# A change to a kernel

A Trainium2 kernel in Tile for eight cores. Each change is traced through the code before it is run; then its result is given, and at the end why.

## The reference

~~~python
import math
import jax, jax.numpy as jnp
from jax import lax
import numpy as np
D_MODEL = 1024
BATCH = 1
SEQ = 512
DEPTH = 2
D_MIX = D_MODEL
D_CONV = D_MIX // 2
CONV_WIDTH = 31
CONV_PAD = CONV_WIDTH // 2
HEAD_DIM = 64
N_Q_HEADS = (D_MIX - D_CONV) // HEAD_DIM
N_KV_HEADS = 2
GQA_GROUP = N_Q_HEADS // N_KV_HEADS
D_ATTN = N_Q_HEADS * HEAD_DIM
D_KV = N_KV_HEADS * HEAD_DIM
D_IN = 2 * D_CONV + D_ATTN + 2 * D_KV
WINDOW = 128
BLOCK = 128
D_FF = 2816
EPS = 1e-6
kernel_name = "hybrid_conformer_conv_swa_alibi_macaron"
def alibi_slopes(n_heads):
    return np.asarray([2.0 ** (-8.0 * (h + 1) / n_heads) for h in range(n_heads)], dtype=np.float32)
def rmsnorm(x, g):
    xf = x.astype(jnp.float32)
    y = xf * lax.rsqrt(jnp.mean(xf * xf, axis=-1, keepdims=True) + EPS)
    return (y * g.astype(jnp.float32)).astype(x.dtype)
def layernorm(x, g, b):
    xf = x.astype(jnp.float32)
    mu = jnp.mean(xf, axis=-1, keepdims=True)
    var = jnp.mean(jnp.square(xf - mu), axis=-1, keepdims=True)
    y = (xf - mu) * lax.rsqrt(var + EPS)
    return (y * g.astype(jnp.float32) + b.astype(jnp.float32)).astype(x.dtype)
def swiglu(x, w_gate, w_up, w_down):
    return (jax.nn.silu(x @ w_gate) * (x @ w_up)) @ w_down
def conformer_conv(u, conv_w, conv_b, ln_g, ln_b):
    a, gate = jnp.split(u, 2, axis=-1)
    h = a * jax.nn.sigmoid(gate)
    h = lax.conv_general_dilated(
        h, conv_w[:, None, :].astype(h.dtype),
        window_strides=(1,), padding=[(CONV_PAD, CONV_PAD)],
        dimension_numbers=("NWC", "WIO", "NWC"),
        feature_group_count=D_CONV) + conv_b
    h = layernorm(h, ln_g, ln_b)
    return jax.nn.silu(h)
def windowed_gqa_sink(q, k, v, sink):
    B, S, _ = q.shape
    nb = S // BLOCK
    q = q.reshape(B, nb, BLOCK, N_KV_HEADS, GQA_GROUP, HEAD_DIM)
    pad = ((0, 0), (WINDOW, WINDOW), (0, 0))
    kp = jnp.pad(k, pad).reshape(B, nb + 2, BLOCK, N_KV_HEADS, HEAD_DIM)
    vp = jnp.pad(v, pad).reshape(B, nb + 2, BLOCK, N_KV_HEADS, HEAD_DIM)
    kb = jnp.concatenate([kp[:, 0:nb], kp[:, 1:nb + 1], kp[:, 2:nb + 2]], axis=2)
    vb = jnp.concatenate([vp[:, 0:nb], vp[:, 1:nb + 1], vp[:, 2:nb + 2]], axis=2)
    scale = 1.0 / math.sqrt(HEAD_DIM)
    scores = jnp.einsum("bnqkgd,bnskd->bnkgqs", q, kb).astype(jnp.float32) * scale
    dist = (jnp.arange(BLOCK)[:, None] + BLOCK) - jnp.arange(3 * BLOCK)[None, :]
    key_pos = jnp.arange(nb)[:, None] * BLOCK - BLOCK + jnp.arange(3 * BLOCK)[None, :]
    valid = (jnp.abs(dist) <= WINDOW)[None] & ((key_pos >= 0) & (key_pos < S))[:, None, :]
    slopes = jnp.asarray(alibi_slopes(N_Q_HEADS)).reshape(N_KV_HEADS, GQA_GROUP)
    bias = -slopes[:, :, None, None] * jnp.abs(dist).astype(jnp.float32)
    scores = jnp.where(valid[None, :, None, None], scores + bias[None, None], -jnp.inf)
    sink_b = sink.astype(jnp.float32).reshape(N_KV_HEADS, GQA_GROUP)[None, None, :, :, None, None]
    m = jnp.maximum(jnp.max(scores, axis=-1, keepdims=True), sink_b)
    p = jnp.exp(scores - m)
    denom = jnp.sum(p, axis=-1, keepdims=True) + jnp.exp(sink_b - m)
    o = jnp.einsum("bnkgqs,bnskd->bnqkgd", (p / denom).astype(v.dtype), vb)
    return o.reshape(B, S, D_ATTN)
def setup_float32(seed: int = 0) -> dict:
    key = jax.random.key(0)
    ks = jax.random.split(key, 24)
    f32 = jnp.float32
    def nrm(k, shape, scale):
        return jax.random.normal(k, shape, f32) * scale
    def gain(k, shape):
        return 1.0 + 0.02 * jax.random.normal(k, shape, f32)
    return {
        "x": jax.random.normal(ks[0], (BATCH, SEQ, D_MODEL), f32),
        "ffn1_norm": gain(ks[1], (DEPTH, D_MODEL)),
        "ffn1_w_gate": nrm(ks[2], (DEPTH, D_MODEL, D_FF), D_MODEL ** -0.5),
        "ffn1_w_up": nrm(ks[3], (DEPTH, D_MODEL, D_FF), D_MODEL ** -0.5),
        "ffn1_w_down": nrm(ks[4], (DEPTH, D_FF, D_MODEL), D_FF ** -0.5),
        "mix_norm": gain(ks[5], (DEPTH, D_MODEL)),
        "w_in": nrm(ks[6], (DEPTH, D_MODEL, D_IN), D_MODEL ** -0.5),
        "conv_w": nrm(ks[7], (DEPTH, CONV_WIDTH, D_CONV), CONV_WIDTH ** -0.5),
        "conv_b": nrm(ks[8], (DEPTH, D_CONV), 0.01),
        "conv_ln_g": gain(ks[9], (DEPTH, D_CONV)),
        "conv_ln_b": nrm(ks[10], (DEPTH, D_CONV), 0.01),
        "attn_sink": nrm(ks[11], (DEPTH, N_Q_HEADS), 0.5),
        "out_norm_conv": gain(ks[12], (DEPTH, D_CONV)),
        "out_norm_attn": gain(ks[13], (DEPTH, D_ATTN)),
        "w_out": nrm(ks[14], (DEPTH, D_MIX, D_MODEL), D_MIX ** -0.5),
        "ffn2_norm": gain(ks[15], (DEPTH, D_MODEL)),
        "ffn2_w_gate": nrm(ks[16], (DEPTH, D_MODEL, D_FF), D_MODEL ** -0.5),
        "ffn2_w_up": nrm(ks[17], (DEPTH, D_MODEL, D_FF), D_MODEL ** -0.5),
        "ffn2_w_down": nrm(ks[18], (DEPTH, D_FF, D_MODEL), D_FF ** -0.5),
        "final_norm": gain(ks[19], (D_MODEL,)),
    }
def reference_float32(x, ffn1_norm, ffn1_w_gate, ffn1_w_up, ffn1_w_down, mix_norm, w_in,
              conv_w, conv_b, conv_ln_g, conv_ln_b, attn_sink, out_norm_conv,
              out_norm_attn, w_out, ffn2_norm, ffn2_w_gate, ffn2_w_up, ffn2_w_down,
              final_norm):
    c0 = 2 * D_CONV
    c1 = c0 + D_ATTN
    c2 = c1 + D_KV
    for l in range(DEPTH):
        x = x + 0.5 * swiglu(rmsnorm(x, ffn1_norm[l]), ffn1_w_gate[l], ffn1_w_up[l], ffn1_w_down[l])
        h = rmsnorm(x, mix_norm[l])
        u = h @ w_in[l]
        y_conv = conformer_conv(u[..., :c0], conv_w[l], conv_b[l], conv_ln_g[l], conv_ln_b[l])
        y_attn = windowed_gqa_sink(u[..., c0:c1], u[..., c1:c2], u[..., c2:], attn_sink[l])
        y = jnp.concatenate([rmsnorm(y_conv, out_norm_conv[l]),
                             rmsnorm(y_attn, out_norm_attn[l])], axis=-1)
        x = x + y @ w_out[l]
        x = x + 0.5 * swiglu(rmsnorm(x, ffn2_norm[l]), ffn2_w_gate[l], ffn2_w_up[l], ffn2_w_down[l])
    return rmsnorm(x, final_norm)
_drawn_inputs = setup_float32
def setup_float32(seed=0):
    import zlib
    import numpy as np
    out = dict(_drawn_inputs(seed))
    spreads = {}
    factors = {'ffn1_norm': 4.496,
     'conv_b': 3.895,
     'conv_ln_g': 12.707,
     'conv_ln_b': 27.69,
     'out_norm_conv': 18.704,
     'out_norm_attn': 16.702,
     'ffn2_norm': 7.03,
     'final_norm': 8.002}
    for name, (base, spread) in spreads.items():
        noise = np.random.default_rng([zlib.crc32(name.encode()), seed]).standard_normal(out[name].shape)
        drawn = base * np.exp(spread * noise) if base else spread * noise
        out[name] = __import__('jax').numpy.asarray(drawn.astype(out[name].dtype))
    for name, factor in factors.items():
        out[name] = (out[name] * factor).astype(out[name].dtype)
    return out
def setup_inputs():
    return {k: jnp.asarray(v).astype(jnp.bfloat16) for k, v in setup_float32(0).items()}
def reference(**inputs):
    out = reference_float32(**{k: v.astype(jnp.float32) for k, v in inputs.items()})
    return jax.tree.map(lambda v: v.astype(jnp.bfloat16), out)
~~~

## The kernel

This version passes the check below. Parts that the changes do not touch are left out, as marked.

~~~python
import concourse.bass as bass
from concourse import mybir
BF = mybir.dt.bfloat16
F32 = mybir.dt.float32
I32 = mybir.dt.int32
ALU = mybir.AluOpType
ACTF = mybir.ActivationFunctionType
AX = mybir.AxisListType
D = 1024
SEQ = 512
NL = 2
C = 128
NC = 4
FF = 352
MT = [(0, 128), (128, 128), (256, 96)]
EPS = 1e-6
ALL = ("core_a", "core_b", "hbm")
def input_shard_spec():
    return {
        "ffn1_w_gate": (None, None, ALL),
        "ffn1_w_up": (None, None, ALL),
        "ffn1_w_down": (None, ALL, None),
# ... lines 23 to 31 left out
        "attn_sink": (None, ALL),
        "out_norm_conv": (None, ALL),
        "out_norm_attn": (None, ALL),
        "w_out": (None, None, ALL),
    }
class Event:
    def __init__(self):
        self.t = None
class Plan:
    def __init__(self):
        self.free = {}
        self.dma = 0.0
        self.recent = []
        self.begin = 1.6
        self.units = list(range(8))
        self.live = []
        self.now = 0.0
        self.seq = 0
    def find(self, k):
        return self.units[0] if self.units else None
    def grab(self, k):
        return self.units.pop(0)
    def give(self, key):
        self.units.append(key)
    def spawn(self, gen, prio, t=None):
        self.seq += 1
        item = [self.now if t is None else t, prio, self.seq, gen, None, None]
        self.live.append(item)
        self.step(item)
    def step(self, item, value=None):
        keep = self.now
        self.now = item[0]
        try:
            item[4] = item[3].send(value)
        except StopIteration:
            self.live.remove(item)
        self.now = keep
    def start(self, item):
        kind, a, b = item[4]
        if kind == "W":
            if a.t is None:
                return None
            return max(item[0], a.t)
        if kind == "A":
            if self.find(a) is None:
                return None
            return item[0]
        if item[5] is None or item[5] == a and a != "V":
            lag = 0.0
        else:
            lag = 0.27 if a == "PE" else (0.2 if item[5] == "PE" else 0.13)
        return max(item[0] + lag, self.free.get(a, 0.0))
    def keep_warm(self, t):
        f = self.free.get("PE", self.begin)
        n = int((t - f - 0.15) / FILL)
        if n <= 0 or not self.units:
            return
        for _ in range(n):
            self.filler(self.units[0])
        self.recent.append((f, f + n * FILL))
    def run(self):
        while self.live:
            best = None
            for item in self.live:
                t = self.start(item)
                if t is None:
                    continue
                key = (t if item[4][0] == "E" else t - 1e-3, item[1], item[2])
                if best is None or key < best[0]:
                    best = (key, item, t)
            assert best is not None, [i[4] for i in self.live]
            t0 = best[2]
            pick = best
            for item in self.live:
                t = self.start(item)
                if t is not None and item[4][0] == "E" and best[1][4][0] == "E" and item[4][1] == best[1][4][1] and t <= t0 + 0.1:
                    key = (item[1], t, item[2])
                    if key < (pick[1][1], pick[2], pick[1][2]):
                        pick = (None, item, t)
            item, t = pick[1], pick[2]
            value = None
            kind, a, b = item[4]
            if kind == "E" and a == "PE":
                self.keep_warm(t)
                busy = sum(min(y, t) - max(x, t - 3.4) for x, y in self.recent if y > t - 3.4)
                if busy < 1.25:
                    b = b * 1.55
                self.recent = [r for r in self.recent if r[1] > t - 3.4] + [(t, t + b)]
            if kind == "E":
                self.free[a] = t + b
                item[0] = t + b
                item[5] = a
            elif kind == "A":
                value = self.grab(a)
                item[0] = t
                item[5] = None
            else:
                item[0] = t
                if kind == "W":
                    item[5] = None
            self.step(item, value)
def PE(us):
    return ("E", "PE", us)
def DV(cols, k=0.00104):
    return ("E", "V", 0.065 + cols * k)
def AC(cols):
    return ("E", "A", 0.09 + cols * 0.00084)
def PL(cols):
    return ("E", "P", 0.36 + cols * 0.15)
def wait(ev):
    return ("W", ev, None)
def take(res):
    return ("A", res, None)
MM = 0.068
FILL = 0.22
PRIO = {k: 10 + i for i, k in enumerate(("1_0_01", "1_0_2", "1_0_3", "2_0_0", "2_0_1", "2_0_23", "1_1_01", "1_1_2", "1_1_3",
                                         "2_1_2", "2_1_3", "2_1_0", "2_1_1"))}
BUFS = {"hT": 3, "rb": 4, "gsc": 3, "fth": 3, "guq": 3, "cv": 3, "mx": 3, "pbx": 2, "rr": 3}
ALIAS = {"xg": "pbx", "wps": "rr", "srow": "row", "lnrow": "row", "ssr": "row", "sq0": "of", "junk": "of"}
SIZE = {"row": 2048, "of": 2048, "pbx": 4096, "hT": 1536, "gsc": 2048, "rr": 2048, "wps": 2048, "t1": 2048, "t2": 1024, "xsend": 512,
        "sq": 512, "xsf": 512}
class Kernel:
    def __init__(self, tc, ins, outs, pool, work, psum):
        self.tc, self.nc, self.ins, self.out = tc, tc.nc, ins, outs[0]
        self.pool, self.work, self.psum = pool, work, psum
        self.sem_i = 0
        self.loads = []
        self.held = []
        self.banks = [psum.tile([128, 512], F32, name=f"bank{i}", tag=f"bank{i}", bufs=1) for i in range(8)]
        self.plan = Plan()
        self.plan.filler = self.filler
    def rsq(self, out, t):
        self.nc.gpsimd.tensor_tensor(out, t, self.mhalf[:t.shape[0], :].to_broadcast(list(t.shape)), ALU.pow)
    def filler(self, key):
        self.nc.tensor.matmul(self.banks[key][:, 0:384], self.warm[:, 0:128], self.warm[:], start=True, stop=True)
    def P(self, shape, dt, name):
        return self.pool.tile(shape, dt, name=name)
    def W(self, shape, dt, tag, bufs=None):
        name, tag = tag, ALIAS.get(tag, tag)
        size = 2 if dt == BF else 4
        n = 1
        for d in shape[1:]:
            n *= d
        full = SIZE.get(tag)
        if full is None:
            full = 1024 if n >= 128 and dt == F32 and shape[1] != 384 else n * size
        t = self.work.tile([128, full // size], dt, name=name, tag=tag, bufs=bufs or BUFS.get(tag, 2))
        t = t[:shape[0], 0:n]
        if len(shape) == 3:
            t = t.rearrange("p (a b) -> p a b", a=shape[1])
        elif len(shape) == 4:
            t = t.rearrange("p (a b c) -> p a b c", a=shape[1], b=shape[2])
        return t
    def pget(self, shape, dt):
        n = 1
        for d in shape[1:]:
            n *= d
        size = n * (2 if dt == BF else 4)
        key = yield ("A", None, None)
        t = self.banks[key][:, 0:(size + 3) // 4]
        t = t[:shape[0]]
        if dt == BF:
            t = t.bitcast(BF)
        if len(shape) == 3:
            t = t.rearrange("p (a b) -> p a b", a=shape[1])
        self.held.append((t, key))
        return t
    def drop(self, t):
        for i, (o, key) in enumerate(self.held):
            if o is t:
                del self.held[i]
                self.plan.give(key)
                return
        raise KeyError
    def send(self, out_ap, in_ap, dur, ev=None, **kw):
        yield ("E", "P", 0.05)
        s = self.cc.sems[self.sem_i]
        self.sem_i += 1
        inc = self.cc.remote_dma_broadcast_einops(out_ap, in_ap, remote_sem=s, **kw)
        self.cc.wait_inc(s, inc, acquire=[out_ap])
        p = self.plan
        p.dma = max(p.dma, p.now + 0.5) + dur
        if ev is not None:
            ev.t = max(p.dma + 0.35, p.now + 1.9)
    def load(self, out, in_):
        i = self.nc.sync.dma_start(out=out, in_=in_)
        if len(self.loads) >= self.lag:
            self.tc.add_manual_dep(i.ins, self.loads[-self.lag].ins.name, mybir.DependencyInfo(mybir.DependencyClass.Sync, mybir.DependencyReason.DATA), reason="pace")
        self.loads.append(i)
    def load_ffn(self, l, n, first=False):
        nc, ins = self.nc, self.ins
        if n == 1 and l == 1:
            wg, wu, wd = self.w10
        elif n == 2:
            wg, wu, wd = (self.w20, self.w21)[l]
        else:
            wg = self.P([128, 8, FF], BF, f"wg{n}_{l}")
            wu = self.P([128, 8, FF], BF, f"wu{n}_{l}")
            wd = self.P([128, 3, D], BF, f"wd{n}_{l}")
        g = ins[f"ffn{n}_w_gate"][l].rearrange("(k p) f -> p k f", p=128)
        u = ins[f"ffn{n}_w_up"][l].rearrange("(k p) f -> p k f", p=128)
        d = ins[f"ffn{n}_w_down"][l]
        ld = nc.sync.dma_start if first else self.load
        parts = []
        for q in range(2):
            s = slice(q * 4, q * 4 + 4)
            parts.append((wg[:, s, :], g[:, s, :]))
            parts.append((wu[:, s, :], u[:, s, :]))
        parts.append((wd[:, 0:1, :], d[0:128].rearrange("(k p) f -> p k f", p=128)))
        parts.append((wd[:, 1:2, :], d[128:256].rearrange("(k p) f -> p k f", p=128)))
        parts.append((wd[0:96, 2, :], d[256:352]))
        if first:
            return (wg, wu, wd), parts
        for o, i in parts:
            self.load(o, i)
        return wg, wu, wd
    def load_mix(self, l):
        nc, ins, pid = self.nc, self.ins, self.pid
        if l == 0:
            win = self.P([128, 8, 320], BF, f"win_{l}")
            wo = self.P([128, 8, 128], BF, f"wo_{l}")
        else:
            win, wo = self.wm[0]
        w = ins["w_in"][l].rearrange("(k p) c -> p k c", p=128)
        kv = self.kv
        offs = [pid * 64, pid * 64 + 512, pid * 64 + 1024, kv * 64 + 1536, kv * 64 + 1664]
        for i, o in enumerate(offs):
            self.load(win[:, :, i * 64:(i + 1) * 64], w[:, :, bass.ds(o, 64)])
        v = ins["w_out"][l].rearrange("(a r p) c -> a p r c", a=2, p=64)
        self.load(wo[0:64], v[0])
        self.load(wo[64:128], v[1])
# ... lines 263 to 320 left out
    def load_params(self):
        nc, ins, pid = self.nc, self.ins, self.pid
        par = self.par
        for i, (src, lo, n) in enumerate(((ins["mix_norm"], 0, 128), (ins["ffn2_norm"], 0, 128),
                                          (ins["ffn1_norm"][:, bass.ds(pid * 128, 128)], 0, 128), (ins["conv_b"], 0, 64),
                                          (ins["conv_ln_g"], 0, 64), (ins["conv_ln_b"], 0, 64),
                                          (ins["out_norm_conv"], 0, 64), (ins["out_norm_attn"], 64, 64))):
            nc.sync.dma_start(out=par[2 * i:2 * i + 2, lo:lo + n], in_=src[:, :])
        nc.sync.dma_start(out=self.cw[:, :, 0, :], in_=ins["conv_w"][:, 0:16].rearrange("l i c -> i l c"))
        nc.sync.dma_start(out=self.cw[0:15, :, 1, :], in_=ins["conv_w"][:, 16:31].rearrange("l i c -> i l c"))
# ... lines 331 to 386 left out
    def rms_col(self, p, n, tag):
        v = self.W([128, n], F32, f"{tag}{n}", 4)
        yield DV(n)
        self.nc.vector.tensor_copy(v, p)
        self.drop(p)
        w = self.W([128, n], BF, f"{tag}b{n}", 4)
        yield PL(n)
        self.rsq(w, v)
        return w
    def bcast(self, out, y, n=128):
        self.nc.tensor.matmul(out, y.to_broadcast([128, n]), (self.identf if y.dtype == F32 else self.ident)[:], start=True, stop=True)
# ... lines 398 to 426 left out
    def rms_task(self, st, g, ev, prio, cols=False):
        out = [None, None, Event(), Event(), Event()]
        self.plan.spawn(self.rms(st, g, ev, out, cols), prio)
        return out
# ... lines 431 to 438 left out
        def lx(t, eng):
            eng.dma_start(out=xt[t], in_=x[t * 128:(t + 1) * 128])
        def lp(i, eng):
            eng.dma_start(out=parts[i][0], in_=parts[i][1])
# ... lines 443 to 473 left out
        def square():
            sq = self.W([128, D], BF, "sq0", 2)
            yield AC(1024)
            nc.scalar.activation(sq, xt[t], ACTF.Square, scale=1.0 / 32, accum_out=self.ss[:, t:t + 1])
            done.t = self.plan.now
# ... lines 479 to 508 left out
    def pr(self, bufs, g):
        t0, n = g
        return bufs[t0 // 256][:, :, t0 % 256:t0 % 256 + n]
# ... lines 512 to 522 left out
        def tanh():
            yield AC(n)
            nc.scalar.activation(th[:M], gs[:M, 0, :], ACTF.Tanh, scale=0.5)
            ready.t = self.plan.now
# ... lines 527 to 536 left out
    def ffn(self, w, xgs, g, rout, prio, arrive, last):
# ... lines 538 to 542 left out
        left, done = [], Event()
        for m, (o, M) in enumerate(MT):
            p = (yield from self.pget([128, 2, n], F32))
            for j, ww in enumerate((wg, wu)):
                yield PE(8 * MM * n / 128)
                for k in range(8):
# ... lines 549 to 558 left out
        def ev(oo, p):
            if oo % 2 == 0 or n == 256:
                yield AC(512)
                nc.scalar.copy(pb[:, per * oo:per * oo + per, :], p[:])
            else:
                yield DV(256)
                nc.vector.tensor_copy(pb[:, 4:6, :], p[:, 0:2])
                yield AC(256)
                nc.scalar.copy(pb[:, 6:8, :], p[:, 2:4])
            self.drop(p)
            state.append(oo)
            if len(state) == 8 // per:
                out.t = self.plan.now
        for oo in range(8 // per):
            p = (yield from self.pget([128, per, n], F32))
            for i in range(per):
                o = per * oo + i
                yield PE(3 * MM * n / 128)
                for m, (_, M) in enumerate(MT):
                    nc.tensor.matmul(p[:, i, :], wd[:M, m, o * 128:(o + 1) * 128], hT[:M, m, :], start=m == 0, stop=m == 2)
            self.plan.spawn(ev(oo, p), prio)
        yield wait(out)
        yield from self.send(self.pr(self.R, g), pb, 0.73 * n / 128, arrive, rearrange="R p S f -> S p R f")
    def reduce(self, g, ev):
        nc = self.nc
        t0, n = g
        yield wait(ev)
        R, x = self.pr(self.R, g), self.x[:, t0:t0 + n]
        t1 = self.W([128, 4, n], BF, "t1")
        yield DV(4 * n, 0.00053)
        nc.vector.tensor_add(t1, R[:, 0:4, :], R[:, 4:8, :])
        t2 = self.W([128, 2, n], BF, "t2")
        yield DV(2 * n, 0.00053)
        nc.vector.tensor_add(t2, t1[:, 0:2, :], t1[:, 2:4, :])
        t3 = self.W([128, n], F32, "t3")
        yield DV(n)
        nc.vector.tensor_add(t3, t2[:, 0, :], t2[:, 1, :])
        yield DV(n)
        nc.vector.scalar_tensor_tensor(x, t3, 0.25, x, ALU.mult, ALU.add)
    def gather(self, g, gain, l, xgs, st, ev, evs, prio):
        nc = self.nc
        t0, n = g
        x = self.x[:, t0:t0 + n]
        sq = self.W([128, n], BF, "sq")
        xs = self.W([128, n], BF, "xsend")
        def stat():
            yield DV(n)
            nc.vector.tensor_mul(sq, x, x)
            p = (yield from self.pget([1, n], F32))
            yield PE(MM * n / 128 + 0.05)
            nc.tensor.matmul(p, self.ones[:], sq, start=True, stop=True)
            sr = self.W([1, n], F32, "srow")
            yield AC(n)
            nc.scalar.copy(sr, p)
            self.drop(p)
            yield from self.send(st[0:8, t0:t0 + n], sr, 0.03, evs, repeat="R p f -> S (R p) f")
        yield ("E", "V", 0.0)
        self.plan.spawn(stat(), prio)
        yield AC(n)
        nc.scalar.activation(xs, x, ACTF.Copy, scale=gain[:, l:l + 1])
        yield from self.send(self.pr(xgs, g), xs, 0.73 * n / 128, ev, repeat="R p f -> S p R f")
    def win(self, l, g, ev, rout, done, prio):
        nc = self.nc
        t0, n = g
        k2 = n // C
        yield wait(ev)
        win, xg = self.wm[l][0], self.pr(self.xgA, g)
        sl = slice(t0, t0 + n)
        p = (yield from self.pget([128, 2, n], F32))
        for j in range(2):
            yield PE(8 * MM * n / 128)
            for k in range(8):
                nc.tensor.matmul(p[:, j, :], win[:, k, j * 128:(j + 1) * 128], xg[:, k, :], start=k == 0, stop=k == 7)
        v = (yield from self.pget([128, k2, 64], F32))
        yield PE(8 * 0.033 * k2)
        for i in range(k2):
            for k in range(8):
                nc.tensor.matmul(v[:, i, :], xg[:, k, i * C:(i + 1) * C], win[:, k, 256:320], start=k == 0, stop=k == 7)
        ps = self.W([128, 2, n], F32, "wps")
        yield AC(2 * n)
        nc.scalar.copy(ps, p)
        self.drop(p)
        p = ps
        yield wait(rout[2])
        rb = rout[0]
        gt = self.W([64, n], F32, "gt")
        yield DV(n)
        nc.vector.tensor_mul(gt, p[64:128, 0, :], rb[64:128])
        ar = self.W([64, n], F32, "ar")
        yield ("E", "V", 0.0)
        self.plan.spawn(self.win_gate(l, g, gt, ar, done, prio), prio)
        yield DV(n)
        nc.vector.tensor_mul(ar, p[0:64, 0, :], rb[0:64])
        yield DV(n)
        nc.vector.scalar_tensor_tensor(self.qT[:, sl], p[0:64, 1, :], 0.125, rb[0:64], ALU.mult, ALU.mult)
        yield DV(n)
        nc.vector.tensor_mul(self.kT[:, sl], p[64:128, 1, :], rb[64:128])
        self.drop(rb)
        yield wait(rout[4])
        y = rout[1]
        for i in range(k2):
            yield AC(64)
            nc.scalar.activation(self.v[:, t0 // C + i, :], v[:, i, :], ACTF.Copy, scale=y[:, i:i + 1])
        self.drop(v)
        done[1].t = self.plan.now
    def win_gate(self, l, g, gt, ar, done, prio):
        nc = self.nc
        t0, n = g
        yield AC(n)
        nc.scalar.activation(gt, gt, ACTF.Tanh, scale=0.5)
        z = 1 if t0 == 0 else 0
        yield ("E", "V", 0.02)
        yield DV(n)
        nc.vector.scalar_tensor_tensor(self.h2[0:64, 15 + t0:15 + t0 + n], gt, 1.0, ar, ALU.add, ALU.mult)
        yield DV(n)
        nc.vector.scalar_tensor_tensor(self.h2[64:128, t0 - 1 + z:t0 - 1 + n], gt[:, z:], 1.0, ar[:, z:], ALU.add, ALU.mult)
        done[0].t = self.plan.now
    def conv(self, l, g, ev, arrive):
        nc = self.nc
        t0, n = g
        yield wait(ev)
        p = (yield from self.pget([64, n], F32))
        cd = self.cd[l]
        yield PE(16 * MM * n / 128)
        for i in range(16):
            nc.tensor.matmul(p[:], cd[:, i, :], self.h2[:, i + t0:i + t0 + n], start=i == 0, stop=i == 15)
        cq = self.W([64, 2, n], BF, "cv")
        cv = cq[:, 0, :]
        yield DV(n)
        nc.vector.tensor_scalar(cv, p[:], self.cb[0:64, l:l + 1], None, ALU.add)
        sq = cq[:, 1, :]
        yield AC(n)
        nc.scalar.activation(sq, p[:], ACTF.Square, bias=self.cb[0:64, l:l + 1])
        self.drop(p)
        s = (yield from self.pget([2, n], F32))
        yield PE(0.15 * n / 128)
        nc.tensor.matmul(s, self.selc[:, 0:2], cv, start=True, stop=False)
        nc.tensor.matmul(s, self.selc[:, 2:4], sq, start=False, stop=True)
        sr = self.W([2, n], F32, "lnrow")
        yield AC(n)
        nc.scalar.copy(sr, s)
        self.drop(s)
        self.cv[t0] = cv
        yield from self.send(self.lnst[0:16, t0:t0 + n], sr, 0.05, arrive, repeat="R p f -> S (R p) f")
    def attn(self, l, b, yt, ysq, off, ev, done):
        nc = self.nc
        lo, hi = max(b - 1, 0), min(b + 2, NC)
        n = (hi - lo) * C
        bo = (lo - (b - 1)) * C
        yield wait(ev)
        s = (yield from self.pget([128, 384], F32))
        yield PE(2 * MM * n / 128)
        nc.tensor.matmul(s[:, :n], self.ident[:], self.bias[:, bo:bo + n], start=True, stop=False)
        nc.tensor.matmul(s[:, :n], self.qT[:, b * C:(b + 1) * C], self.kT[:, lo * C:hi * C], start=False, stop=True)
        mx = self.W([128, 1], F32, "mx")
        yield DV(n)
        nc.vector.tensor_reduce(mx, s[:, :n], AX.X, ALU.max)
        nm = self.W([128, 1], F32, "nm")
        sk = self.sink[:, l:l + 1]
        yield DV(60)
        nc.vector.tensor_scalar(nm, mx, sk, -1.0, ALU.max, ALU.mult)
        pe = self.W([128, 384], BF, "pe")
        sm = self.W([128, 1], F32, "sm")
        yield AC(n + 60)
        nc.scalar.activation(pe[:, :n], s[:, :n], ACTF.Exp, bias=nm, accum_out=sm)
        self.drop(s)
        es = self.W([128, 1], F32, "es")
        yield AC(60)
        nc.scalar.activation(es, sk, ACTF.Exp, bias=nm)
        dn = self.W([128, 1], F32, "dn")
        yield DV(60)
        nc.vector.tensor_add(dn, sm, es)
        rc = self.W([128, 1], F32, "rc")
        yield DV(1)
        nc.vector.reciprocal(rc, dn)
        pn = self.W([128, 384], BF, "pn")
        yield DV(n, 0.0004)
        nc.vector.tensor_scalar(pn[:, :n], pe[:, :n], rc, None, ALU.mult)
        pt = (yield from self.pget([128, 3, C], BF))
        yield PE(MM * n / 128)
        for i in range(hi - lo):
            nc.tensor.transpose(pt[:, i, :], pn[:, i * C:(i + 1) * C], self.ident[:])
        pT = self.W([128, 3, C], BF, "pT")
        yield AC(n)
        nc.scalar.copy(pT[:, :hi - lo, :], pt[:, :hi - lo, :])
        self.drop(pt)
        po = (yield from self.pget([128, C], F32))
        yield PE(MM * n / 128)
        for i in range(hi - lo):
            nc.tensor.matmul(po[64:128], self.v[:, lo + i, :], pT[:, i, :], start=i == 0, stop=i == hi - lo - 1)
        yield AC(C)
        nc.scalar.activation(yt[64:128, off:off + C], po[64:128], ACTF.Copy, scale=self.ona[64:128, l:l + 1])
        yield AC(C)
        nc.scalar.activation(ysq[64:128, off:off + C], po[64:128], ACTF.Square)
        self.drop(po)
        done.t = self.plan.now
    def conv2(self, l, g, yt, ysq, ev, attn_done, arrY, arrS, prio):
        nc = self.nc
        t0, n = g
        k = n // C
        st = self.lnst
        yield wait(ev)
        q = (yield from self.pget([128, 2, k], F32))
        yield PE(0.15 * k)
        for i in range(k):
            nc.tensor.matmul(q[:, :, i], st[:, t0 + i * C:t0 + (i + 1) * C], self.lsel[:], start=True, stop=True)
        m = self.W([128, 2, k], F32, f"lnm{k}")
        yield DV(2)
        nc.vector.tensor_copy(m, q)
        self.drop(q)
        m2 = self.W([128, k], F32, f"lnm2{k}")
        yield DV(2)
        nc.vector.tensor_mul(m2, m[:, 0, :], m[:, 0, :])
        ve = self.W([128, k], F32, f"lnve{k}")
        yield DV(2)
        nc.vector.tensor_sub(ve, m[:, 1, :], m2)
        yield DV(1)
        nc.vector.tensor_scalar(ve, ve, EPS, None, ALU.max)
        vb = self.W([128, k], BF, f"lnvb{k}")
        powed = Event()
        def power():
            yield PL(k)
            self.rsq(vb, ve)
            powed.t = self.plan.now
        yield ("E", "V", 0.0)
        self.plan.spawn(power(), prio)
        pm = (yield from self.pget([64, n], F32))
        yield PE(0.25 * k)
        for i in range(k):
            self.bcast(pm[:, i * C:(i + 1) * C], m[:, 0, i:i + 1], 64)
        z1 = self.W([64, n], F32, "z1")
        yield DV(n)
        nc.vector.tensor_sub(z1, self.cv[t0], pm)
        self.drop(pm)
        yield wait(powed)
        pr = (yield from self.pget([64, n], F32))
        yield PE(0.08 * k)
        for i in range(k):
            self.bcast(pr[:, i * C:(i + 1) * C], vb[:, i:i + 1], 64)
        yield DV(n)
        nc.vector.tensor_mul(z1, z1, pr)
        self.drop(pr)
        th = self.W([64, n], F32, "lth")
        thd = Event()
        def tanh():
            yield AC(n)
            nc.scalar.activation(th, z1, ACTF.Tanh, scale=self.lng[0:64, l:l + 1], bias=self.lnb[0:64, l:l + 1])
            thd.t = self.plan.now
        yield ("E", "V", 0.0)
        self.plan.spawn(tanh(), prio)
        zz = self.W([64, n], F32, "zz")
        yield DV(n)
        nc.vector.tensor_scalar(zz, z1, self.lng[0:64, l:l + 1], self.lnb[0:64, l:l + 1], ALU.mult, ALU.add)
        yield wait(thd)
        yield DV(n)
        nc.vector.scalar_tensor_tensor(th, th, 1.0, zz, ALU.add, ALU.mult)
        for a in attn_done:
            yield wait(a)
        def stat():
            yield AC(n)
            nc.scalar.activation(ysq[0:64, :], th, ACTF.Square)
            s = (yield from self.pget([2, n], F32))
            yield PE(MM * n / 128 + 0.05)
            nc.tensor.matmul(s, self.sel2b[:], ysq, start=True, stop=True)
            sr = self.W([2, n], F32, "ssr")
            yield AC(n)
            nc.scalar.copy(sr, s)
            self.drop(s)
            yield from self.send(self.yst[0:16, t0:t0 + n], sr, 0.03, arrS, repeat="R p f -> S (R p) f")
        self.plan.spawn(stat(), prio)
        yield DV(n)
        nc.vector.tensor_scalar(yt[0:64, :], th, self.onc[0:64, l:l + 1], None, ALU.mult)
        yield from self.send(self.pr(self.Y, g), yt, 0.73 * n / 128, arrY, repeat="R p f -> S p R f")
    def wout(self, l, g, arrY, arrS, ev, evs, prio, last):
        nc = self.nc
# ... lines 834 to 892 left out
    def last_down(self, wd, hT, g, arrive):
# ... lines 894 to 897 left out
        def ev(f, p):
            if f == 0:
                yield AC(512)
                nc.scalar.copy(pb[:, 0:512], p[:])
            else:
                yield DV(512)
                nc.vector.tensor_copy(pb[:, 512:], p[:])
            self.drop(p)
            left.append(f)
            if len(left) == 2:
                out.t = self.plan.now
        for f in range(2):
            p = (yield from self.pget([128, 512], F32))
            yield PE(12 * MM)
            for m, (_, M) in enumerate(MT):
                nc.tensor.matmul(p[:], hT[:M, m, :], wd[:M, m, f * 512:(f + 1) * 512], start=m == 0, stop=m == 2)
            self.plan.spawn(ev(f, p), 10)
        yield wait(out)
        self.pre[c].t = self.plan.now
        yield from self.send(self.Rf[c], pb, 0.73, arrive, rearrange="R (S p) f -> S (R p) f")
    def last_x(self, g):
        t0, n = g
        k = n // C
        xs = self.W([128, 8, k, 16], BF, "xsf")
        yield AC(n)
        self.nc.scalar.copy(xs, self.x[:, t0:t0 + n].rearrange("p (k s q) -> p s k q", k=k, s=8))
        yield from self.send(self.Xr[:, :, t0 // C:t0 // C + k, :], xs, 0.1 * k, None, rearrange="R p S k q -> S p R k q")
# ... lines 925 to 934 left out
        def square(f):
            yield AC(512)
            nc.scalar.activation(junk, pf[f][:], ACTF.Square, scale=0.25, accum_out=ss[:, f:f + 1])
            mark()
        def gain(f):
            fs = slice(f * 512, (f + 1) * 512)
            yield DV(512)
            nc.vector.tensor_mul(xg[:, fs], pf[f][:], self.gfin[0:16, fs])
            mark()
        def mark():
            left.append(0)
            if len(left) == 4:
                both.t = self.plan.now
# ... lines 948 to 972 left out
        def right():
            yield AC(512)
            nc.scalar.activation(of[:, 512:], xg[:, 512:], ACTF.Copy, scale=y)
            sent.t = self.plan.now
# ... lines 977 to 981 left out
        yield from self.send(self.O[c], of, 0.73, None, repeat="R p f -> S (R p) f")
        nc.sync.dma_start(out=self.out[0, c * C:(c + 1) * C, :], in_=self.O[c])
    def run(self):
# ... lines 985 to 1006 left out
        self.w20 = (self.P([128, 8, FF], BF, "wg2_0"), self.P([128, 8, FF], BF, "wu2_0"), self.P([128, 3, D], BF, "wd2_0"))
        xt, self.g8, xo, w10 = self.start_loads()
        self.setup()
        self.load_params()
        shared = [t[:] for t in (*self.xgA, *self.xgB, *self.xgC, *self.R, *self.Y, self.yst, self.lnst, self.stA, self.stB,
                                 self.Xr)]
        with tc.collective(replica_groups=[list(range(8))], shared_outs=shared, sems=90) as cc:
            self.cc = cc
            self.w10 = w10
            self.wm = [None, None]
            w1, w2 = [w10, None], [None, None]
            ET = mybir.EngineType
            with tc.manual_schedule(engines={ET.PE, ET.Activation, ET.DVE, ET.Pool}):
                self.flow(xt, xo, w1, w2)
    def flow(self, xt, xo, w1, w2):
        plan = self.plan
        self.pre = [Event() for _ in range(NC)]
        G = {"01": (0, 256), "0": (0, 128), "1": (128, 128), "2": (256, 128), "3": (384, 128), "23": (256, 256)}
        E = {}
        def ev(name):
            return E.setdefault(name, Event())
        def startup():
            plan.free["A"] = 3.6
            self.g8e = Event()
            self.ss = self.P([128, NC], F32, "ss")
            plan.spawn(self.start_g(), 1, 0.0)
            sq = [Event() for _ in range(NC)]
            xe = [Event() for _ in range(NC)]
            for t in range(NC):
                e = Event()
                e.t = (2.7, 2.9, 8.1, 8.9)[t]
                plan.spawn(self.start_x(t, xt, e, sq[t], xe[t]), 1 + t)
            for t in (1, 2, 3):
                key = "1_0_01" if t == 1 else f"1_0_{t}"
                out = [None, None, ev("r" + key)]
                E["rout" + key] = out
                if t == 1:
                    plan.spawn(chain(self.start_r(0, 2, out, sq[0:2]), out), 1)
                else:
                    plan.spawn(chain(self.start_r(t, 1, out, sq[t:t + 1]), out), 1)
            yield wait(xe[0])
            yield wait(xe[1])
            ev("x1_0_01").t = max(plan.now, 5.2)
            for t in (2, 3):
                yield wait(xe[t])
                ev(f"x1_0_{t}").t = plan.now
            self.wm[0] = self.load_mix(0)
            w2[0] = self.load_ffn(0, 2)
            plan.spawn(later(), 0)
        def clear():
            nc = self.nc
            e = Event()
            e.t = 9.0
            yield wait(e)
            yield ("E", "P", 2.4)
            nc.gpsimd.memset(self.stA[:], D * EPS)
            nc.gpsimd.memset(self.stB[:], D * EPS)
            nc.gpsimd.memset(self.lnst[:], 512 * EPS)
            nc.gpsimd.memset(self.yst[:], 512 * EPS)
        def later():
            e = Event()
            e.t = 14.3
            yield wait(e)
            yield from self.setup2()
            p = (yield from self.pget([128, NC, 128], BF))
            yield PE(0.3)
            for t in range(NC):
                self.nc.tensor.transpose(p[:, t, :], xo[:, t, :], self.ident[:])
            self.x = self.P([128, SEQ], F32, "xres")
            yield DV(512)
            self.nc.vector.tensor_copy(self.x[:], p.rearrange("p a b -> p (a b)"))
            self.drop(p)
            ev("setup").t = plan.now
            yield from self.setup3()
        def chain(gen, out):
            yield from gen
            out[2].t = plan.now
        def ffn_seq(l, n, groups):
            for i, s in enumerate(groups):
                g = G[s]
                key = f"{n}_{l}_{s}"
                last = n == 2 and l == NL - 1
                first = n == 1 and l == 0
                if not first:
                    E["rout" + key] = self.rms_task(self.stA if n == 1 else self.stB, g, ev("st" + key), 2)
                ready = ev("x" + key)
                plan.spawn(ffn_one((w1 if n == 1 else w2), n, l, s, key, g, last, ready, PRIO[key]), PRIO[key])
        def ffn_one(ws, n, l, s, key, g, last, ready, prio):
            yield wait(ready)
            yield from self.ffn(ws[l], self.xgC if n == 1 else self.xgB, g, E["rout" + key], prio, ev("A" + key), last)
            if n == 1 and s == "3" and l == 0:
                w1[1] = self.load_ffn(1, 1)
        def rg(l, n, s):
            g = G[s]
            key = f"{n}_{l}_{s}"
            yield wait(ev("setup"))
            yield from self.reduce(g, ev("A" + key))
            if n == 1:
                yield from self.gather(g, self.g_mix, l, self.xgA, self.stA, ev(f"xm_{l}_{s}"), ev(f"stm_{l}_{s}"), 3)
            else:
                nk = {"0": "0", "1": "1", "23": "23"}[s]
                yield from self.gather(g, self.g_f1, 1, self.xgC, self.stA, ev(f"x1h_{nk}"), ev(f"st1h_{nk}"), 3)
        def both(a, b, c):
            yield wait(a)
            yield wait(b)
            c.t = plan.now
        def mix(l):
            last = l == NL - 1
            yt = {s: self.W([128, G[s][1]], BF, "yt" + s, 1) for s in ("0", "1", "23")}
            ysq = {s: self.W([128, G[s][1]], BF, "ysq" + s, 1) for s in ("0", "1", "23")}
            for s, p in ((("01", 3), ("2", 4), ("3", 5)) if l == 0 else (("01", 3), ("2", 4), ("3", 3.5))):
                plan.spawn(rg(l, 1, s), p)
                r = self.rms_task(self.stA, G[s], ev(f"stm_{l}_{s}"), p, True)
                plan.spawn(self.win(l, G[s], ev(f"xm_{l}_{s}"), r, (ev(f"h_{l}_{s}"), ev(f"q_{l}_{s}")), p), p)
            for s, src, p in ((("0", "01", 3), ("1", "2", 4), ("23", "3", 5)) if l == 0 else (("0", "01", 3), ("1", "2", 5), ("23", "3", 4))):
                bl = [(int(c), i) for i, c in enumerate(s)]
                plan.spawn(self.conv(l, G[s], ev(f"h_{l}_{src}"), ev(f"ln_{l}_{s}")), p)
                done = []
                for b, i in bl:
                    d = Event()
                    done.append(d)
                    plan.spawn(self.attn(l, b, yt[s], ysq[s], i * C, ev(f"q_{l}_{src}"), d), p)
                plan.spawn(self.conv2(l, G[s], yt[s], ysq[s], ev(f"ln_{l}_{s}"), done, ev(f"Y_{l}_{s}"), ev(f"ys_{l}_{s}"), p), p)
                plan.spawn(self.wout(l, G[s], ev(f"Y_{l}_{s}"), ev(f"ys_{l}_{s}"), ev(f"xw_{l}_{s}"), ev(f"stw_{l}_{s}"), p, last), p)
        def main():
            for l in range(NL):
                last = l == NL - 1
                if l == 1:
                    E["x1_1_01"] = Event()
                    plan.spawn(both(ev("x1h_0"), ev("x1h_1"), E["x1_1_01"]), 1)
                    E["st1_1_01"] = Event()
                    plan.spawn(both(ev("st1h_0"), ev("st1h_1"), E["st1_1_01"]), 1)
                    for s in ("2", "3"):
                        E[f"x1_1_{s}"] = ev("x1h_23")
                        E[f"st1_1_{s}"] = ev("st1h_23")
                groups = ("01", "2", "3")
                seq = lambda: ffn_seq(l, 1, groups)
                started = mix_later(l)
                plan.spawn(started, 1)
                seq()
                g2 = ("0", "1", "2", "3") if last else ("0", "1", "23")
                for s in g2:
                    src = "23" if s in "23" else s
                    E[f"x2_{l}_{s}"] = ev(f"xw_{l}_{src}")
                    E[f"st2_{l}_{s}"] = ev(f"stw_{l}_{src}")
                    if last:
                        plan.spawn(self.finish(int(s), self.pre[int(s)], ev(f"A2_{l}_{s}")), 2)
                    else:
                        plan.spawn(rg(l, 2, s), 4)
                ffn_seq(l, 2, g2)
            yield wait(ev("xw_0_23"))
            self.wm[1] = self.load_mix(1)
            w2[1] = self.load_ffn(1, 2)
            self.load(self.gfin[:], self.ins["final_norm"][:].partition_broadcast(128))
            plan.spawn(scale_gain(), 50)
        def scale_gain():
            e = Event()
            e.t = plan.now + 20.0
            yield wait(e)
            yield DV(512)
            self.nc.vector.tensor_scalar(self.gfin[:], self.gfin[:], 0.25, None, ALU.mult)
        def mix_later(l):
            yield wait(ev(f"A1_{l}_01"))
            mix(l)
        plan.spawn(clear(), 1, 0.0)
        plan.spawn(startup(), 1, 0.0)
        plan.spawn(main(), 1, 0.0)
        plan.run()
def kernel(tc, ins, outs):
    with (
        tc.sbuf_pool(name="keep", bufs=1) as pool,
        tc.sbuf_pool(name="work", bufs=2) as work,
        tc.psum_pool(name="psum", bufs=2) as psum,
    ):
        Kernel(tc, ins, outs, pool, work, psum).run()
~~~

## The check

Each version is built for the chip and then run in the instruction-level simulator with its race detector on. The run must end, and the outputs must be finite and agree with the reference within bounds. A version can fail by a data race, a semaphore race, a deadlock, NaN or inf, wrong values, a read of memory that it has not written, or a refusal by the build. The simulator fills memory that was never written with NaN and refuses most reads of bytes that still belong to an earlier tile. Tile gives a tile its slot at its first write; tiles of one tag take their slots in the order in which the code first writes them, while other ready work may be reordered; a deadlock over slots is found when the kernel is built.

## Change 1, to the kernel above

~~~diff
--- before.py
+++ after.py
@@ -144,7 +144,7 @@
     return ("A", res, None)
 MM = 0.068
 FILL = 0.22
-PRIO = {k: 10 + i for i, k in enumerate(("1_0_01", "1_0_2", "1_0_3", "2_0_0", "2_0_1", "2_0_23", "1_1_01", "1_1_2", "1_1_3",
+PRIO = {k: 10 + i for i, k in enumerate(("1_0_01", "1_0_2", "1_0_3", "2_0_0", "2_0_1", "2_0_23", "1_1_2", "1_1_3", "1_1_01",
                                          "2_1_2", "2_1_3", "2_1_0", "2_1_1"))}
 BUFS = {"hT": 3, "rb": 4, "gsc": 3, "fth": 3, "guq": 3, "cv": 3, "mx": 3, "pbx": 2, "rr": 3}
 ALIAS = {"xg": "pbx", "wps": "rr", "srow": "row", "lnrow": "row", "ssr": "row", "sq0": "of", "junk": "of"}
@@ -676,7 +676,8 @@
     def conv(self, l, g, ev, arrive):
         nc = self.nc
         t0, n = g
-        yield wait(ev)
+        for e in ev:
+            yield wait(e)
         p = (yield from self.pget([64, n], F32))
         cd = self.cd[l]
         yield PE(16 * MM * n / 128)
@@ -705,7 +706,8 @@
         lo, hi = max(b - 1, 0), min(b + 2, NC)
         n = (hi - lo) * C
         bo = (lo - (b - 1)) * C
-        yield wait(ev)
+        for e in ev:
+            yield wait(e)
         s = (yield from self.pget([128, 384], F32))
         yield PE(2 * MM * n / 128)
         nc.tensor.matmul(s[:, :n], self.ident[:], self.bias[:, bo:bo + n], start=True, stop=False)
@@ -1119,13 +1121,14 @@
                 r = self.rms_task(self.stA, G[s], ev(f"stm_{l}_{s}"), p, True)
                 plan.spawn(self.win(l, G[s], ev(f"xm_{l}_{s}"), r, (ev(f"h_{l}_{s}"), ev(f"q_{l}_{s}")), p), p)
             for s, src, p in ((("0", "01", 3), ("1", "2", 4), ("23", "3", 5)) if l == 0 else (("0", "01", 3), ("1", "2", 5), ("23", "3", 4))):
+                need = {"01": ("01",), "2": ("01", "2"), "3": ("01", "2", "3")}[src]
                 bl = [(int(c), i) for i, c in enumerate(s)]
-                plan.spawn(self.conv(l, G[s], ev(f"h_{l}_{src}"), ev(f"ln_{l}_{s}")), p)
+                plan.spawn(self.conv(l, G[s], [ev(f"h_{l}_{x}") for x in need], ev(f"ln_{l}_{s}")), p)
                 done = []
                 for b, i in bl:
                     d = Event()
                     done.append(d)
-                    plan.spawn(self.attn(l, b, yt[s], ysq[s], i * C, ev(f"q_{l}_{src}"), d), p)
+                    plan.spawn(self.attn(l, b, yt[s], ysq[s], i * C, [ev(f"q_{l}_{x}") for x in need], d), p)
                 plan.spawn(self.conv2(l, G[s], yt[s], ysq[s], ev(f"ln_{l}_{s}"), done, ev(f"Y_{l}_{s}"), ev(f"ys_{l}_{s}"), p), p)
                 plan.spawn(self.wout(l, G[s], ev(f"Y_{l}_{s}"), ev(f"ys_{l}_{s}"), ev(f"xw_{l}_{s}"), ev(f"stw_{l}_{s}"), p, last), p)
         def main():
~~~

### Trace

1. The hunks in order.
   - `PRIO`: the three layer-1 first-FFN keys change rank. `1_1_2` becomes 16, `1_1_3` becomes 17 and `1_1_01` becomes 18. This alters the emission order on PE, ACT, DVE and Pool, and so the first-write order of work tags such as `hT`, `gsc`, `pbx`.
   - `conv`: one wait becomes a loop over a list of plan events, before its `pget`.
   - `attn`: the same, before its `pget`.
   - `mix`: `need` is built and the lists of `h_` and `q_` events are passed.
   - No shape, bank count, semaphore count or tile size changes.

2. Do the new lists cover what is read? `win_gate` puts h[t] at column 15+t of the lower half and at column t-1 of the upper half. `conv` reads columns i+t0 to i+t0+n-1 for i from 0 to 15, so it touches h[t0-15] to h[t0+n+15].
   - Group "0" reaches h[143], inside "01" (0 to 255).
   - Group "1" reaches h[271], which needs "01" and "2".
   - Group "23" starts at h[241] and needs all three.
   - `need` gives exactly these. The pad columns belong to setup lines that are left out and are not altered.

3. Attention is checked the same way. Block 0 reads keys of blocks 0 and 1, from "01". Block 1 reads 0 to 2, from "01" and "2". Block 2 reads 1 to 3, from all three. Block 3 reads 2 and 3, which the longer list also covers. `done[1].t` is set after qT, kT and v are written and `done[0].t` after both h2 writes, so no reader is emitted ahead of its writer.

4. Are the arguments well formed? The only printed callers of `conv` and `attn` are the two changed in `mix`, and both pass lists. An event whose time has passed returns `max(item[0], a.t)`, so consecutive waits yield the latest time. Keys "01", "2" and "3" are those that `win` is spawned with, so each event gets a time.

5. Could the plan itself stall? `mix_later(1)` still waits for `ev(f"A1_{l}_01")`. With the new order this may be the last of the three, while groups 2 and 3 have already arrived in R. Neither `1_1_2` nor `1_1_3` waits for anything in `mix(1)`: both become ready on `x1h_23`, which comes from layer 0. The event graph has no cycle. `rg` then meets times already set.

6. Remote buffers. A core sends R of group 2 in layer 1 only after `x1h_23` has come from all eight cores. Each core issues that gather after its own `reduce` of `2_0_23`, which is the previous reader of those R columns. The gather of `stA` and `xgA` for a group still follows reception of that group's R from every core, after those cores ran that group's FFN. Groups use disjoint columns through `pr` and `t0:t0+n`. Reordering groups removes none of these dependences, and sends stay at one semaphore each.

7. `h2`, `qT`, `kT` and `v` are rewritten in layer 1, perhaps in another group order. Their readers and writers are local engine instructions, so the synchronisation generated between accesses covers the overwrites. Emission also keeps layer 0 first: the reduction after `A1_1_01` lies behind all the layer-0 `wout` groups, through `x1h_0`, `x1h_1` and, on the 2 and 3 path, `x1h_23`.

8. Slots: can preemption of `1_1_01` create a cycle? `x1_1_01` is ready before `x1h_23`, so 01 normally starts first, and 2 and 3 overtake it on PE once they are ready. `hT` has three slots of 1536 bytes per partition, and 01, 2 and 3 need exactly three. The second FFN of layer 1 cannot ask for a fourth, since it comes after `mix(1)`, which comes after `A1_1_01`.

9. `pbx` has two slots, and three FFNs write a `pb`. The bad order is a first write by 01, then by 2, then by 3, with 01's remaining ACT copies behind 3's first copy. Then 3's copy on ACT waits for a free `pbx` slot, and 01's send, which would free one, waits for 01's copies behind it in the ACT FIFO. The Trainium skill's tensor-engine page describes the ACT queue as strict FIFO, so that order would hang unless the send of 2 frees the other slot. It needs 01 to be partly through its down projection when 2 and 3 overtake it.

10. Timing from the printed costs. Write T for `x1h_1`, about 6.5 us after `2_0_1` ends.
    - `2_0_23` takes 3*2*8*0.068*2 = 6.5 us of gate/up on PE plus 3.3 us of down and some tail, so it ends near T+5.
    - Its copies, a 1.46 us send, four DVE ops (about 1.6 us), the ACT scale and the second send place `x1h_23` near T+12.
    - `1_1_01` gets PE at roughly T+5 and ends gate/up near T+11.5. Its down would begin near T+13.
    - From T+12, groups 2 and 3 win every PE choice. Each has 3.3 us of gate/up, with 2's gating tail covered by 3's matmuls, so 2's down comes before 01 finds a gap.

    First writes of `pb` are then 2, 3, 01 or 2, 01, 3. In both, the third tile waits for the send of 2, which is complete in emission order. The estimate is a microsecond or two from the bad order, and `ffn` is partly left out, so a residual risk stays open.

11. The smaller tags `gsc`, `fth` and `guq` have three slots each and their users are partly left out. A starved 01 tile would have to be passed by three new writes on one engine. PE needs 16*0.068 = 1.09 us per new m tile, which leaves DVE and ACT gaps for 01 to finish. No printed line shows a cycle.

12. `mix(1)` with three groups ready together. `t1` and `xsend` have two slots each. DVE choices within 0.1 us go by priority 3, 3.5, 4, so 01 runs its chain from t1 to x before the next `t1` is written. The third `xsend` write waits for a send emitted earlier on Pool. `win` drops `p` right after its ACT copy, so three `v` banks and any `rb` banks stay below eight. The `rr` tag has three slots for three `wps` tiles; any use of it in `rms` is left out.

13. Weighing: the waits are complete, remote ordering is unchanged and spaces are constant. The riskiest new access is the third `pb` first write into two `pbx` slots. By the estimate, group 2's `pb` is first-written before that of 01, and this closes the cycle. Forecast: the version passes, with a hang over slots as the main alternative.

Verdict before the run: it passes the check (chance of passing: 64 in 100).

### Result

The version passed the check.

## Why change 1 passed

A near version gave wrong values:

~~~text
AssertionError: relative error 2.800775e-01 > 2e-2
assert 0.2800775386352831 < 0.02
~~~

From that version to this one:

~~~diff
--- before.py
+++ after.py
@@ -677,5 +677,6 @@
         nc = self.nc
         t0, n = g
-        yield wait(ev)
+        for e in ev:
+            yield wait(e)
         p = (yield from self.pget([64, n], F32))
         cd = self.cd[l]
@@ -706,5 +707,6 @@
         n = (hi - lo) * C
         bo = (lo - (b - 1)) * C
-        yield wait(ev)
+        for e in ev:
+            yield wait(e)
         s = (yield from self.pget([128, 384], F32))
         yield PE(2 * MM * n / 128)
@@ -1120,11 +1122,12 @@
                 plan.spawn(self.win(l, G[s], ev(f"xm_{l}_{s}"), r, (ev(f"h_{l}_{s}"), ev(f"q_{l}_{s}")), p), p)
             for s, src, p in ((("0", "01", 3), ("1", "2", 4), ("23", "3", 5)) if l == 0 else (("0", "01", 3), ("1", "2", 5), ("23", "3", 4))):
+                need = {"01": ("01",), "2": ("01", "2"), "3": ("01", "2", "3")}[src]
                 bl = [(int(c), i) for i, c in enumerate(s)]
-                plan.spawn(self.conv(l, G[s], ev(f"h_{l}_{src}"), ev(f"ln_{l}_{s}")), p)
+                plan.spawn(self.conv(l, G[s], [ev(f"h_{l}_{x}") for x in need], ev(f"ln_{l}_{s}")), p)
                 done = []
                 for b, i in bl:
                     d = Event()
                     done.append(d)
-                    plan.spawn(self.attn(l, b, yt[s], ysq[s], i * C, ev(f"q_{l}_{src}"), d), p)
+                    plan.spawn(self.attn(l, b, yt[s], ysq[s], i * C, [ev(f"q_{l}_{x}") for x in need], d), p)
                 plan.spawn(self.conv2(l, G[s], yt[s], ysq[s], ev(f"ln_{l}_{s}"), done, ev(f"Y_{l}_{s}"), ev(f"ys_{l}_{s}"), p), p)
                 plan.spawn(self.wout(l, G[s], ev(f"Y_{l}_{s}"), ev(f"ys_{l}_{s}"), ev(f"xw_{l}_{s}"), ev(f"stw_{l}_{s}"), p, last), p)
~~~

Moving `"1_1_01"` behind `"1_1_2"` and `"1_1_3"` could break most easily where a layer-1 reader crosses into columns of another group. `conv` for "1" reads up to h[271] and back to h[113], so it needs the `win` writes of "01" and "2". For "23" it starts at h[241] and needs all three. `attn` for block 1 reads keys of blocks 0 to 2.

`h2`, `qT`, `kT` and `v` carry no layer index. Tile takes dependences from the order in which the code writes instructions, so a reader emitted before `win_gate` or `win` of "01", or of "2" for the readers of "23", gets layer 0's bytes without a race. That is finite and wrong. `need` and the two loops `for e in ev:` make emission follow every writer.

The near version keeps the reordered `PRIO` but waits only for `ev(f"h_{l}_{src}")` and `ev(f"q_{l}_{src}")`. Its relative error of 0.28 fits such stale reads; the message does not name which reader came early. The three hunks separating it from the passing version only lengthen these waits.

The original kernel carried the same short waits. There "01" and then "2" came before "3" in `PRIO`, so their writes were emitted in time by plan timing, with no event behind it. The deciding rule comes from the code together with Tile's order-based dependences.

On a chip. No chip run of this version is shown, and a pass in the simulator leaves that open.

The trace in hindsight. The forecast was right. Steps 2 and 3 decided it, by recounting which groups each reader touches.

Step 7 is false in "lies behind all the layer-0 `wout` groups": `x1_1_01` joins only `x1h_0` and `x1h_1`, which rest on `xw_0_0` and `xw_0_1`. No printed event puts `xw_0_23` before `A1_1_01`; priorities and durations do.

The pass settles the slot doubts of steps 8 to 12 for this build: no cycle arose. Step 10 is an estimate, and steps 8 to 12 lean on `ffn`, partly left out, and `rms`, left out.

Step 12 is false in "01 runs its chain from t1 to x before the next `t1` is written". `start` adds 0.13 us between two DVE steps of one task, which is outside the 0.1 us window of the priority choice, so a second ready `reduce` writes its `t1` right after 01's first add. Step 13 says that the order of the `pb` writes "closes the cycle", where step 10 had argued that this order leaves no cycle. Step 13 ranks the `pbx` slots as riskiest, though the near run shows the early reads were the live hazard.

To carry over. When a change reorders the groups that fill a persistent buffer reused across layers, list every group each reader's columns touch and check that it waits for all of them; Tile takes dependences from emission order, so an early reader gets the old layer's finite data.
